# A change to a kernel

A Trainium2 kernel in raw Bass. Each change is traced through the code before it is run; then its result is given, and at the end why.

## The inputs

From the reference program:

~~~python
D_MODEL = 1024
BATCH = 1
SEQ = 256
DEPTH = 1
HEAD_DIM = 64
A_HEADS = 8
B_HEADS = 8
IDX_HEADS = 8
IDX_DIM = 64
DILATED_PATTERNS = ((128, 1), (512, 4), (2048, 16))
TOPK_MAX = 256
D_A = A_HEADS * HEAD_DIM
D_B = B_HEADS * HEAD_DIM
D_FF = ((8 * D_MODEL + 767) // 768) * 256
ROPE_THETA = 10000.0
RMS_EPS = 1e-6
BLOCK = 128
ATTN_SCALE = HEAD_DIM ** -0.5
IDX_SCALE = (IDX_DIM ** -0.5) * (IDX_HEADS ** -0.5)
IN_SPLITS = (D_A, D_A, D_A, D_B, HEAD_DIM, HEAD_DIM, IDX_HEADS * IDX_DIM, IDX_DIM, IDX_HEADS, D_MODEL, D_MODEL)
IN_OFFSETS = tuple(int(o) for o in np.cumsum(IN_SPLITS)[:-1])
D_IN = int(sum(IN_SPLITS))
MIX_WIDTH = D_MODEL
N_HEADS = (MIX_WIDTH // 2) // HEAD_DIM
N_KV_HEADS = 2
ATTN_WIDTH = N_HEADS * HEAD_DIM
KV_WIDTH = N_KV_HEADS * HEAD_DIM
CONV_CH = MIX_WIDTH - ATTN_WIDTH
CONV_GROUPS = CONV_CH // HEAD_DIM
CONV_W = 31
IN_WIDTH = ATTN_WIDTH + 2 * KV_WIDTH + 2 * CONV_CH
Q_BLOCK = 128
GRID_W = 64
ROPE_AXIS_DIM = HEAD_DIM // 2
def setup_inputs(seed=0):
    out = dict(first_inputs(seed))
    for name, value in second_inputs(seed + 1).items():
        if name != "x":
            out[name + "_2"] = value
    return out
def setup_inputs(seed=0):
    import zlib
    import numpy as np
    out = dict(_drawn_inputs(seed))
    spreads = {}
    factors = {'norm1_g_2': 3.384,
     'q_norm_g_2': 8.0,
     'k_norm_g_2': 8.0,
     'conv_b_2': 15.24,
     'conv_ln_g_2': 13.416,
     'conv_ln_b_2': 24.819,
     'norm2_g_2': 10.3,
     'final_g_2': 8.218}
    for name, (base, spread) in spreads.items():
        noise = np.random.default_rng([zlib.crc32(name.encode()), seed]).standard_normal(out[name].shape)
        drawn = base * np.exp(spread * noise) if base else spread * noise
        out[name] = __import__('jax').numpy.asarray(drawn.astype(out[name].dtype))
    for name, factor in factors.items():
        out[name] = (out[name] * factor).astype(out[name].dtype)
    return out
~~~

## The kernel

This version passes the check below. Parts that the changes do not touch are left out, as marked.

~~~python
from contextlib import ExitStack
import numpy as np
import concourse.bass as bass
from concourse import mybir
F32 = mybir.dt.float32
F32R = mybir.dt.float32r
U32 = mybir.dt.uint32
ALU = mybir.AluOpType
ACT = mybir.ActivationFunctionType
AX_X = mybir.AxisListType.X
P = 128
T = 256
TT = T // P
D = 1024
KD = D // P
HD = 64
NH = 8
FF = 2816
KF = FF // P
TOPK = 64
TAPS = 31
# ... lines 22 to 27 stand in the diff
EARLY_U = 6
PAIR_IN = 2 * 16
ETOP = 16
NGATE = 2 * KD
CC = 4
# ... lines 33 to 39 left out
GRAIN = 2048
POOL_CUTS = 4
RING = 3
GRANULES = (["qi0", "qi1", "small", "qb0", "qb1", "qa0", "qa1", "ka0", "ka1", "va0", "va1"]
# ... lines 44 to 50 stand in the diff
PARTIAL = (["qi0", "qb0", "qa0", "ka0", "va0", "wo0", "wo2"] + [f"dn{j}" for j in range(KF // 2 - 1)]
           + ["q20", "wp0", "wp2"])
READ_BY = {"qi1": ("qi", 1), "small": ("small", 1), "qb1": ("qb", 1), "qa1": ("qa", 1), "ka1": ("ka", 1),
           "va1": ("va", 1), "wo1": ("out", 1, 0), "wo3": ("out", 1, 1), f"dn{KF // 2 - 1}": ("down", 1, 1),
           "kv": ("kv2", 1), "q21": ("q2", 1), "wp1": ("out2", 1, 0), "wp3": ("out2", 1, 1)}
# ... lines 56 to 58 left out
READ_BY |= {f"conv{c}": ("conv", c) for c in range(CC)} | {f"wq{h}": ("query", h) for h in range(NH)}
# ... lines 60 to 65 left out
G_NORM, G_QK, G_TAP, G_CONV, G_KEYS = 0, 32, 160, 160 + CC * TAPS, 160 + CC * TAPS + 3 * CC
NPARAM = G_KEYS + 2 * NKEY
def constants():
# ... lines 69 to 91 left out
    c[:, C_MEAN:C_MEAN + P] = 1.0 / (CC * P)
# ... lines 93 to 96 left out
class Psum:
    POOLS = {"D": (0, 1, 2), "S": (3, 4), "T": (5, 6)}
    def __init__(self, banks, filled, emptied):
        self.banks, self.filled, self.emptied = banks, filled, emptied
        self.at, self.order, self.uses, self.turn = {}, [], [0] * 8, dict.fromkeys(self.POOLS, 0)
        self.started = 0
    def plan(self, pool, name, bank=None):
        if bank is None:
            bank = self.POOLS[pool][self.turn[pool] % len(self.POOLS[pool])]
            self.turn[pool] += 1
        self.at[name] = (bank, self.uses[bank])
        self.order.append(name)
        self.uses[bank] += 1
    def bank(self, name):
        return self.banks[self.at[name][0]]
    def start(self, pe, name, freed=None):
# ... lines 113 to 119 left out
        return self.banks[b]
    def fill(self, ins, name):
        ins.then_inc(self.filled[self.at[name][0]], 1)
    def full(self, eng, name):
        b, n = self.at[name]
        eng.wait_ge(self.filled[b], n + 1)
        return self.banks[b]
    def empty(self, ins, name):
        ins.then_inc(self.emptied[self.at[name][0]], 1)
    def copied(self, eng, name):
        b, n = self.at[name]
        eng.wait_ge(self.emptied[b], n + 1)
def units(kind):
    return [(kind, t, j) for t in range(TT) for j in range(NH // 2)]
# ... lines 134 to 137 left out
GATE_STEPS = {"A": (0, 2, 4, 6), "B": (0, 2, 4, 8), "G": ()}
# ... lines 139 to 142 left out
def nkeys(kind, t):
    return TT if kind == "G" else t + 1
def scored_after(h):
    return {0: [0], 1: []}.get(h, [h - 1]) + ([h] if h == NH - 1 else [])
def plan_psum(ps):
    def norm(i):
        for half in range(2):
            for t in range(TT):
# ... lines 151 to 158 stand in the diff
                ps.plan("D", ("gate", gate_beside(kind, s)))
            if 1 <= s < 9:
# ... lines 161 to 166 stand in the diff
        for t in range(TT):
            ps.plan("D", (block, t))
    for t in range(TT):
        ps.plan("T", ("turn", "qi", t))
    ps.plan("T", ("turn", "k"))
    for t in range(TT):
        ps.plan("D", ("qa", t))
    for t in range(TT):
        ps.plan("T", ("turn", "qb", t))
    for n in range(3):
        ps.plan("S", ("index", n))
    for t in range(TT):
        ps.plan("D", ("ka", t))
    for n in range(3, 6):
        ps.plan("S", ("index", n))
    for t in range(TT):
        ps.plan("T", ("turn", "qa", t))
    for t in range(TT):
        ps.plan("D", ("va", t))
    for t in range(TT):
        ps.plan("T", ("turn", "ka", t))
    attention("A")
    attention("B")
    for c in range(KD):
        ps.plan("D", ("up", c))
    for half in range(2):
        for t in range(TT):
            ps.plan("D", ("out", t, half))
    norm(1)
    for j in range(KF // 2):
        ps.plan("D", ("ffg", j))
        ps.plan("D", ("ffu", j))
    for t in range(TT):
        for half in range(2):
# ... lines 201 to 215 stand in the diff
        ps.plan(None, ("out2", t, 0), bank=t)
    ps.plan(None, ("var",), bank=3)
    for t in range(TT):
        ps.plan(None, ("out2", t, 1), bank=(2, 4)[t])
    norm(3)
    for h in range(NH):
        ps.plan("D", ("query", h))
        for m in scored_after(h):
            ps.plan("S", ("match", m))
    for t in range(TT):
        for half in range(2):
            ps.plan(None, ("mix", t, half), bank=(0, 1, 2, 5)[t * 2 + half])
def kernel_body(nc, x_in, stream, consts_in, params_in, norm_final, norm2_g, final_g,
                           peer_u, peer_v, out):
    with ExitStack() as ctx:
        def sb(name, shape, dt=F32):
            return ctx.enter_context(nc.sbuf_tensor(name, shape, dt))
        def sem(name):
            return ctx.enter_context(nc.semaphore(name))
# ... lines 235 to 239 left out
        raw = [at(f"raw{r}", r * GRAIN, [P, GRAIN]) for r in range(RING)]
        w_hi = [at(f"w_hi{r}", (RING + r) * GRAIN, [P, GRAIN], F32R) for r in range(RING)]
        w_lo = [at(f"w_lo{r}", (2 * RING + r) * GRAIN, [P, GRAIN], F32R) for r in range(RING)]
        m0 = 3 * RING * GRAIN
        gates = at("gates", m0, [P, NGATE, T])
        q0 = m0 + NGATE * T
        qT = {n: at(f"qT_{n}", q0 + i * D, [P, 4, T]) for i, n in enumerate(("qi", "qb", "qa", "ka"))}
        qT["q2"] = qT["qi"]
# ... lines 248 to 254 left out
        conv_in = at("conv_in", m0, [P, CC, T + 2 * PAD])
        conv_a = at("conv_a", m0 + 1144, [P, CC, T])
        conv_b = at("conv_b", m0 + 1144 + D, [P, CC, T])
# ... lines 258 to 260 left out
        tap_diag2 = at("tap_diag2", q0 + 4 * D + 512, [P, PE_TAPS - n1, P])
        tap_diag = [tap_diag1[:, i, :] for i in range(n1)] + [tap_diag2[:, i, :] for i in range(PE_TAPS - n1)]
        assert PE_TAPS - n1 <= 8
# ... lines 264 to 286 left out
        conv_p = at("conv_p", w0 + 4 * D, [P, T])
# ... lines 288 to 339 left out
        banks, double = [], {}
        for b in (0, 1, 2, (3, 4), 5, (6, 7)):
            if isinstance(b, int):
                banks.append(ctx.enter_context(nc.psum_tensor(f"bank{b}", [P, 512], F32)))
            else:
                double[b] = ctx.enter_context(nc.psum_tensor(f"bank{b[0]}_{b[1]}", [P, 1024], F32))
                banks += [double[b][:, 0:512], double[b][:, 512:1024]]
        hn_tile = [double[6, 7], double[3, 4]]
        y_bank = banks[7]
        ps = Psum(banks, filled, emptied)
        plan_psum(ps)
        weight_in = [sem(f"weight_in{r}") for r in range(RING)]
# ... lines 352 to 407 left out
        diag_done = sem("diag_done")
        share_done = sem("share_done")
        fout_done = sem("fout_done")
# ... lines 411 to 421 stand in the diff
            name = GRANULES[n]
            if name in READ_BY:
                ps.full(eng, READ_BY[name])
            else:
                eng.wait_ge(part_read, PARTIAL.index(name) + 1)
        block = ctx.enter_context(nc.Block())
        @block.sync
        def _(sp):
# ... lines 430 to 437 left out
            rounds = NGRAN // RING
            with sp.Fori(1, rounds, 1) as q:
                for r in range(RING):
                    sp.wait_ge(split_done, q * RING + (r - RING + 1))
                    sp.dma_start(raw[r][:, :], stream[bass.ds(q * RING + r, 1), :, :].rearrange("g p n -> (g p) n")).then_inc(weight_in[r], 16)
            for n in range(rounds * RING, NGRAN):
                late = n - RING - (NGRAN - LATE)
                if late < 0:
                    sp.wait_ge(split_done, n - RING + 1)
                else:
                    sp.wait_ge(late_split_done, late + 1)
                sp.dma_start(raw[n % RING][:, :], stream[n]).then_inc(weight_in[n % RING], 16)
# ... lines 450 to 456 left out
        def _(pe):
            mm = nc.tensor.matmul
            parts_read = [0]
            def mm3(out_ap, left, right, first, last, resumed=False):
                mm(out_ap, left[0], right[0], start=first, stop=False, skip_group_check=resumed)
                mm(out_ap, left[0], right[1], start=False, stop=False, skip_group_check=resumed)
                return mm(out_ap, left[1], right[0], start=False, stop=last, skip_group_check=resumed)
            def granule(name, k):
                n = GRANULES.index(name)
# ... lines 466 to 469 left out
                return [w[n % RING][:, :].rearrange("p (k n) -> p k n", k=k) for w in (w_hi, w_lo)]
            def cut(pair, *index):
                return [x[index] for x in pair]
# ... lines 473 to 494 left out
            def halves_of(fresh):
                if fresh is None:
                    return [range(KD)]
                def wait(half):
                    for t in range(TT):
                        ps.copied(pe, ("norm", fresh, t, half))
# ... lines 501 to 514 left out
            def token_part(out_ap, source, t, w, chunks, beside=False):
                for k in chunks:
                    ins = mm3(out_ap, cut(source, everything, k, slice(t * P, (t + 1) * P)), cut(w, everything, k),
                              k == 0 and not beside, k == chunks[-1], beside or chunks[0] > 0)
                return ins
            def small_cols(gname):
                n = GRANULES.index(gname)
                granule(gname, KD)
                return [w[n % RING][:, 0:KD * SMALL].rearrange("p (k n) -> p k n", k=KD) for w in (w_hi, w_lo)]
            def channels(bank, c, w, col, source, chunks, first=0, beside=False):
                for k in chunks:
                    ins = mm3(bank[:, c * T:(c + 1) * T], cut(w, everything, k - first, slice(col, col + P)),
                              cut(source, everything, k), k == first and not beside, k == chunks[-1],
                              beside or chunks[0] > first)
                return ins
            def pair(gname, name, fresh=None):
                w = granule(gname, KD)
                bank = ps.start(pe, name)
                for chunks in halves_of(fresh):
                    for c in range(2):
                        ins = channels(bank, c, w, c * P, hT, chunks, beside=c == 1)
                ps.fill(ins, name)
            def turn(source, name, n):
# ... lines 538 to 541 left out
            def turn_queries(name, b, count, tiles=range(TT)):
                for t in tiles:
                    pe.wait_ge(rotated_done, count + t)
                    turn(lambda c: rotated[:, b, t, c * P:(c + 1) * P], ("turn", name, t), 4)
# ... lines 546 to 550 left out
            turn_queries("qi", 0, 1)
            pe.wait_ge(rotated_done, 4)
            turn(lambda c: rotated[:, 1, c % 2, (c // 2) * P:(c // 2 + 1) * P], ("turn", "k"), 4)
            tokens("qa", ("qa0", "qa1"), hT)
            turn_queries("qb", 0, 5)
            def index_unit(n):
# ... lines 557 to 559 left out
                for i, h in enumerate(heads):
                    rows = slice(HD * (h % 2), HD * (h % 2) + HD)
                    ins = mm(bank[:, i * nk:(i + 1) * nk], qT["qi"][rows, h // 2, t * P:(t + 1) * P],
                             kT[rows, 0, 0:nk], start=True, stop=True)
                ps.fill(ins, ("index", n))
            for t in range(TT):
                ps.copied(pe, ("turn", "qi", t))
            ps.copied(pe, ("turn", "k"))
# ... lines 568 to 571 left out
                index_unit(n)
            turn_queries("qa", 1, 7)
            tokens("va", ("va0", "va1"), hT)
            turn_queries("ka", 0, 9)
# ... lines 576 to 585 stand in the diff
                        bank = ps.start(pe, ("scores",) + todo[s])
                        for i, h in enumerate(pair_of(j)):
                            rows = slice(HD * (h % 2), HD * (h % 2) + HD)
                            ins = mm(bank[:, i * nk:(i + 1) * nk], queries[rows, h // 2, t * P:(t + 1) * P],
                                     key_of(h)[rows, 0:nk], start=True, stop=True)
                        ps.fill(ins, ("scores",) + todo[s])
                    f = gate_beside(kind, s)
                    if f is not None:
                        pair(f"gate{f}", ("gate", f))
                    if 1 <= s < 9:
                        _, t, j = todo[s - 1]
                        nb = nkeys(kind, t)
                        pe.wait_ge(exp_done, 8 * index + s)
                        turn(lambda c: E_sb[:, (s - 1) % 2, c * P:(c + 1) * P], ("probs",) + todo[s - 1], 2 * nb)
                    if s == 7:
                        turn_y(kind, index, 0)
                    if s >= 2:
                        _, t, j = todo[s - 2]
                        nb = nkeys(kind, t)
                        ps.copied(pe, ("probs",) + todo[s - 2])
                        if j == 0 and 2 * index + t:
                            pe.wait_ge(y_emptied, 2 * index + t)
                        for i, h in enumerate(pair_of(j)):
                            for kb in range(nb):
# ... lines 610 to 619 stand in the diff
                        pe.wait_ge(tap_diag_done, 1)
                        ps.copied(pe, ("conv", 3))
                        ps.start(pe, ("taps",))
                    ins = mm(ps.bank(("taps",))[:, 0:T], tap_diag[i], conv_in[:, 3, TAPS - PE_TAPS + i:TAPS - PE_TAPS + i + T],
                             start=i == 0, stop=i == PE_TAPS - 1)
                    if i == PE_TAPS - 1:
                        ps.fill(ins, ("taps",))
            def turn_y(kind, index, t):
                pe.wait_ge(y_emptied, 2 * index + t + 1)
                turn(lambda c: y_tok[:, c * P:(c + 1) * P], ("y", kind, t), 4)
            for name in ("qa", "ka"):
                for t in range(TT):
                    ps.copied(pe, ("turn", name, t))
            for t in range(TT):
                ps.copied(pe, ("va", t))
            attention("A", 0, qT["qa"], lambda h: qT["ka"][:, h // 2, :], lambda kb, h: va[:, kb, h * HD:(h + 1) * HD])
            for t in range(TT):
                ps.copied(pe, ("turn", "qb", t))
            attention("B", 1, qT["qb"], lambda h: kT[:, 1, :], lambda kb, h: vb[:, kb, :])
            for kind in "AB":
                for t in range(TT):
                    ps.copied(pe, ("y", kind, t))
# ... lines 642 to 648 left out
            def merged_halves():
                for half in range(2):
                    for c in range(4 * half, 4 * half + 4):
                        ps.copied(pe, ("up", c))
# ... lines 653 to 657 left out
            for j in range(KF // 2):
                pair(f"ffg{j}", ("ffg", j), fresh=None if j else 1)
                pair(f"ffu{j}", ("ffu", j))
            accs = [[ps.start(pe, ("down", t, half)) for half in range(2)] for t in range(TT)]
            for j in range(KF // 2):
# ... lines 663 to 669 left out
                                      cut(w, everything, i, slice(half * 512, (half + 1) * 512)), k == 0, k == KF - 1)
                        if j == KF // 2 - 1:
                            ps.fill(ins, ("down", t, half))
# ... lines 673 to 688 stand in the diff
            for c in range(CC):
                if c % 2 == 0:
                    pe.wait_ge(conv_done, c // 2 + 1)
                ins = mm(bank[:, 0:T], mean_w, conv_a[:, c, :], start=c == 0, stop=c == CC - 1)
            ps.fill(ins, ("mean",))
            def half_sum(q, chunks):
                w = granule(f"wp{q}", KD)
# ... lines 696 to 700 left out
                if chunks[-1] == KD - 1 and q % 2 == 0:
                    partly_read(f"wp{q}", ins)
            for t in range(TT):
                ps.copied(pe, ("y", "G", t))
# ... lines 705 to 707 left out
            for c in range(CC):
                if c % 2 == 0:
                    pe.wait_ge(square_done, c // 2 + 1)
                ins = mm(bank[:, 0:T], mean_w, conv_b[:, c, :], start=c == 0, stop=c == CC - 1)
# ... lines 712 to 722 left out
            def key_scores(h):
                ps.copied(pe, ("query", h))
# ... lines 725 to 731 left out
            for h in range(NH):
                pair(f"wq{h}", ("query", h), fresh=None if h else 3)
# ... lines 734 to 764 left out
        def _(act):
            activation = nc.scalar.activation
            steps = [0]
            def settle(ins):
                steps[0] += 1
                ins.then_inc(act_step, 1)
                act.wait_ge(act_step, steps[0])
            warmed = [0]
            def warm(function):
                activation(spare[:, warmed[0]:warmed[0] + 1], consts[:, C_IOTA + 1:C_IOTA + 2], function)
                warmed[0] += 1
            def norm_sums(i):
                if i:
                    warm(ACT.Sqrt)
                for t in range(TT):
# ... lines 780 to 788 left out
                    if i == t == 0:
                        prepare("qi0", 0)
            def both_sums():
                warm(ACT.Sqrt)
# ... lines 793 to 806 left out
            def prepare(name, ahead=RING - 1):
                while prepared[0] <= min(GRANULES.index(name) + ahead, NGRAN - 1):
                    n = prepared[0]
                    act.wait_ge(weight_in[n % RING], 16 * (n // RING + 1))
                    if n >= RING:
                        was_read(act, n - RING)
                    activation(w_hi[n % RING][:, :], raw[n % RING][:, :], ACT.Copy).then_inc(high_done, 1)
                    prepared[0] += 1
# ... lines 815 to 825 left out
            def copy_turned(name, out_ap):
                bank = ps.full(act, name)
                ps.empty(activation(out_ap, bank[:, :].rearrange("p (c t) -> p c t", c=4), ACT.Copy), name)
            def index_relu(n):
                bank = ps.full(act, ("index", n))
                if n >= 2:
                    act.wait_ge(relu_used, n - 1)
                ps.empty(activation(relu[:, n % 2, :], bank[:, :], ACT.Relu), ("index", n))
# ... lines 834 to 841 stand in the diff
                        act.wait_ge(max_done, 8 * index + s + 1)
                        if s >= 2:
                            ps.full(act, ("probs",) + todo[s - 2])
                        for i, h in enumerate(pair_of(j)):
                            source = ps.bank(("scores",) + todo[s]) if kind == "G" else S_sb[:, s % 2, :]
                            ins = activation(E_sb[:, s % 2, i * nk:(i + 1) * nk], source[:, i * nk:(i + 1) * nk], ACT.Exp,
                                             bias=negmax[:, index, t, h:h + 1], scale=SCALE if kind == "G" else 1.0,
# ... lines 849 to 853 left out
                    if f is not None:
                        prepare(f"gate{f}")
# ... lines 856 to 858 left out
                    if s >= 1:
                        name = ("probs",) + todo[s - 1]
                        n = 2 * nkeys(kind, todo[s - 1][1]) * P
# ... lines 862 to 865 left out
                if kind == "B":
                    prepare("gate7", RING)
                high_of_y(kind, base, 1)
            def sigmoid_of_gates(half):
                for f in (4, 5) if half == 0 else (6, 7):
                    ps.copied(act, ("gate", f))
# ... lines 872 to 875 left out
            prepare("qb1")
            for t in range(TT):
                copy_turned(("turn", "qi", t), qT["qi"][:, :, t * P:(t + 1) * P])
            name = ("turn", "k")
            ps.empty(activation(kT[:, :, :].rearrange("p w t -> p (w t)"), ps.full(act, name)[:, :], ACT.Copy), name)
            prepare("qa1")
            for t in range(TT):
                copy_turned(("turn", "qb", t), qT["qb"][:, :, t * P:(t + 1) * P])
            for n in range(3):
                index_relu(n)
            prepare("ka1")
            for n in range(3, 6):
                index_relu(n)
            for t in range(TT):
                copy_turned(("turn", "qa", t), qT["qa"][:, :, t * P:(t + 1) * P])
            prepare("va1")
# ... lines 892 to 894 left out
            for t in range(TT):
                copy_turned(("turn", "ka", t), qT["ka"][:, :, t * P:(t + 1) * P])
# ... lines 897 to 900 left out
            for c in range(KD):
                act.wait_ge(merged_sum, c + 1)
                activation(merged_hi[:, c, :], ps.bank(("up", c))[:, 0:T], ACT.Copy).then_inc(merged_high, 1)
                if c % 2:
                    prepare(f"up{c // 2}", RING)
            prepare("wo3")
# ... lines 907 to 913 left out
            for j in range(KF // 2):
                prepare(f"ffg{j}")
# ... lines 916 to 919 left out
                prepare(f"ffu{j}")
                if j:
                    high_of_ff(j - 1)
            high_of_ff(KF // 2 - 1)
# ... lines 924 to 933 stand in the diff
                prepare("kv" if n < TT else "q21")
                bank = ps.full(act, name)
                if n >= 2:
                    act.wait_ge(head_var_done, n - 1)
                activation(relu[:, n % 2, 0:cols], bank[:, 0:cols], ACT.Square).then_inc(head_sq_done, 1)
# ... lines 939 to 948 stand in the diff
                pair = slice(2 * half, 2 * half + 2)
                activation(conv_b[:, pair, :], conv_a[:, pair, :], ACT.Square).then_inc(square_done, 1)
            warm(ACT.Sqrt)
            act.wait_ge(lvar_done, 1)
            activation(rstd_c[:, 1, :], rstd_c[:, 0, :], ACT.Sqrt).then_inc(lroot_done, 1)
            warm(ACT.Silu)
            for half in range(2):
                act.wait_ge(lnorm_done, half + 1)
                for c in range(2 * half, 2 * half + 2):
                    ins = activation(conv_b[:, c, :], conv_a[:, c, :], ACT.Silu,
                                     bias=params[:, G_CONV + 2 * CC + c:G_CONV + 2 * CC + c + 1],
                                     scale=params[:, G_CONV + CC + c:G_CONV + CC + c + 1])
# ... lines 961 to 964 left out
            prepare("wp3")
# ... lines 966 to 972 left out
            def copy_match(h):
                bank = ps.full(act, ("match", h))
                out_ap = match[:, :, :].rearrange("p (t h) n -> p t h n", t=TT)[:, :, h, :]
                activation(out_ap, bank[:, :].rearrange("p (t n) -> p t n", t=TT), ACT.Copy)\
                    .then_inc(match_done, 1 if h < NH - 1 else 1 + NH)
            for h in range(NH):
                prepare(f"wq{h}")
# ... lines 980 to 982 left out
            def expert_weights(g, b, first=False):
                act.wait_ge(experts_ready, g + 1)
                activation(c_exp[:, b, :], c_top[:, b, :], ACT.Exp, bias=c_neg[:, b, :],
# ... lines 986 to 989 left out
                for q in range(4):
                    if not first:
# ... lines 992 to 995 left out
            expert_weights(0, 0, first=True)
# ... lines 997 to 999 left out
            warm(ACT.Sqrt)
# ... lines 1001 to 1009 left out
        def _(dve):
# ... lines 1011 to 1014 left out
            def settle(ins):
                steps[0] += 1
                ins.then_inc(dve_step, 1)
                if in_loop[0]:
                    dve.wait_ge(dve_step, loop_step)
                    dve.reg_add(loop_step, loop_step, 1)
                else:
                    dve.wait_ge(dve_step, steps[0])
# ... lines 1023 to 1028 left out
            def norm_scale(i, t):
                n = TT * i + t
                dve.wait_ge(sumsq_done, n + 1)
                v.tensor_scalar(column(var, n), column(sumsq, n), 1.0 / D, EPS, ALU.mult, ALU.add).then_inc(var_done, 1)
# ... lines 1033 to 1071 left out
            def rope(source, heads, t, out_ap):
# ... lines 1073 to 1079 left out
                if out_ap.shape == (P, n):
                    return v.tensor_tensor(out_ap, source, b, ALU.add)
                return v.tensor_tensor(out_ap, row(source, 2, n), row(b, 2, n), ALU.add)
            def rope_queries(name, b, before):
                for t in range(TT):
                    bank = ps.full(dve, (name, t))
                    if before is not None:
                        ps.full(dve, before(t))
# ... lines 1088 to 1113 left out
            rope_queries("qb", 0, lambda t: ("turn", "qi", t))
            rope_queries("qa", 1, lambda t: ("turn", "k"))
            def index_sum(n):
                t, heads = IDX_UNITS[n]
                nk = (t + 1) * P
                ps.copied(dve, ("index", n))
                for i, h in enumerate(heads):
# ... lines 1121 to 1123 left out
                    else:
                        ins = v.scalar_tensor_tensor(score[:, t, 0:nk], part, wi[:, t, h:h + 1], score[:, t, 0:nk],
                                                     ALU.mult, ALU.add)
# ... lines 1127 to 1132 left out
            rope_queries("ka", 0, lambda t: ("turn", "qb", t))
            for n in range(3, 6):
                index_sum(n)
            for t in range(TT):
                nk = (t + 1) * P
                settle(v.scalar_tensor_tensor(score[:, t, 0:nk], score[:, t, 0:nk], IDX_SCALE, table(C_CAUSAL, t, T)[:, 0:nk],
                                              ALU.mult, ALU.add))
            def select_round(t):
                nk = (t + 1) * P
                settle(v.max(top8[:, :], score[:, t, 0:nk]))
                settle(v.match_replace(score[:, t, 0:nk], top8[:, :], score[:, t, 0:nk], TAKEN))
            def select_mask(t):
# ... lines 1145 to 1160 stand in the diff
                    if (tap, c) == (TAPS - 1, 1):
                        dve.wait_ge(dve_step, steps[0])
                        v.memset(flag[:, :], 0.0).then_inc(conv_done, 1)
                        dve.wait_ge(conv_done, 1)
                del my_taps[:n]
            def attention(kind, index, bias):
                todo = units(kind)
                for s in range(len(todo)):
# ... lines 1169 to 1174 stand in the diff
                        settle(v.tensor_reduce(pair, bank[:, 0:2 * nk].rearrange("p (h n) -> p h n", h=2), AX_X, ALU.max))
                        v.tensor_scalar(pair, pair, -SCALE, None, ALU.mult).then_inc(max_done, 1)
                    else:
# ... lines 1178 to 1180 left out
                        elif index:
                            dve.wait_ge(exp_done, 8 * index)
                        ps.empty(v.scalar_tensor_tensor(scaled, bank[:, 0:2 * nk].rearrange("p (h n) -> p h n", h=2), SCALE,
# ... lines 1184 to 1198 stand in the diff
                    if s == 6 and kind != "G":
                        normalise(kind, index, 0)
                    if s == 7:
                        low_of_y(kind, index, 0)
                normalise(kind, index, 1)
                if kind == "G":
                    conv_end()
                low_of_y(kind, index, 1)
            def conv_end():
# ... lines 1208 to 1215 stand in the diff
            def low_of_y(kind, index, t):
                base = 4 if kind == "B" else 0
                where = (slice(None), slice(base, base + 4), slice(t * P, (t + 1) * P))
# ... lines 1219 to 1221 left out
            def normalise(kind, index, t):
                dve.wait_ge(exp_done, 8 * index + 4 * t + 4)
                settle(v.reciprocal(rden[:, index, t, :], den[:, index, t, :]))
                dve.wait_ge(pv_done, 8 * index + 4 * t + 4)
                if index or t:
                    before = ("y", kind, 0) if t else ("y", "ABG"[index - 1], 1)
                    ps.full(dve, before)
                v.tensor_tensor(y_tok[:, :].rearrange("p (h n) -> p h n", h=NH), y_bank[:, :].rearrange("p (h n) -> p h n", h=NH),
                                each(rden[:, index, t, :], NH, HD), ALU.mult).then_inc(y_emptied, 1)
# ... lines 1231 to 1236 left out
            for c in range(KD):
# ... lines 1238 to 1243 left out
                v.tensor_tensor(bank[:, 0:T], bank[:, 0:T], other, ALU.add).then_inc(merged_sum, 1)
# ... lines 1245 to 1254 left out
            for j in range(KF // 2):
                bank = ps.full(dve, ("ffu", j))
                ps.copied(dve, ("ffg", j))
                part = full[:, j % 4, :]
                ps.empty(v.tensor_tensor(part, part, bank[:, :], ALU.mult), ("ffu", j))
                ps.copied(dve, ("ffu", j))
# ... lines 1261 to 1264 left out
            for i in range(PE_TAPS):
                ins = v.tensor_scalar(tap_diag[i], ident, tap_weight(TAPS - PE_TAPS + i, 3), None, ALU.mult)
# ... lines 1267 to 1269 left out
            first, second = slice(TT * 2, TT * 3), slice(TT * 3, TT * 4)
            dve.wait_ge(sumsq_done, TT * 4)
            v.tensor_scalar(root[:, second], sumsq[:, second], 1.0 / D, None, ALU.mult)
            settle(v.tensor_scalar(var[:, first], sumsq[:, first], 1.0 / D, EPS, ALU.mult, ALU.add))
            v.scalar_tensor_tensor(var[:, second], var[:, first], EPS, root[:, second], ALU.mult, ALU.add).then_inc(var_done, 2 * TT)
# ... lines 1275 to 1281 left out
            def head_norm(n, bank, heads):
                b = n % 2
                dve.wait_ge(head_sq_done, n + 1)
                settle(v.tensor_reduce(head_ss[:, b, 0:heads], relu[:, b, 0:heads * HD].rearrange("p (h w) -> p h w", w=HD), AX_X, ALU.add))
                v.tensor_scalar(head_var[:, b, 0:heads], head_ss[:, b, 0:heads], 1.0 / HD, EPS, ALU.mult, ALU.add).then_inc(head_var_done, 1)
# ... lines 1287 to 1292 left out
            def axial(t, heads, w, a, b):
# ... lines 1294 to 1297 left out
                    five = lambda ap: ap.rearrange("p (h g s w) -> p h g s w", g=2, s=2, w=HD // 4)[:, :, g]
                    sine = turn_tab[:, t, 2 * w + 1, :].rearrange("p (g s w) -> p g s w", g=2, s=2)[:, g]
                    ins = v.tensor_tensor(five(b), five(z)[:, :, ::-1, :], sine.unsqueeze(1).broadcast_to([P, heads, 2, HD // 4]), ALU.mult)
# ... lines 1301 to 1313 stand in the diff
                v.tensor_copy(v2[:, t, :], bank[:, 2 * HD:4 * HD])
                ins = head_norm(t, bank, 2)
                ps.empty(ins, ("kv2", t))
                ps.copied(dve, ("kv2", t))
                a, b = tmp[:, 1, 0:P], tmp[:, 1, P:2 * P]
                axial(t, 2, 1, a, b)
                pair = lambda ap: ap.rearrange("p (h w) -> p h w", h=2).unsqueeze(2).broadcast_to([P, 2, 2, HD])
                v.tensor_tensor(rotated[:, 0, t, 0:2 * P].rearrange("p (h s w) -> p h s w", h=2, s=2), pair(a), pair(b),
# ... lines 1322 to 1328 stand in the diff
                ps.empty(ins, ("q2", t))
                ps.copied(dve, ("q2", t))
                axial(t, NH, 0, rotated[:, 1, t, :], tmp[:, 1, :])
# ... lines 1332 to 1337 stand in the diff
                pair = conv_a[:, 2 * half:2 * half + 2, :]
                ins = v.tensor_tensor(pair, pair, row(bank[:, 0:T], 2, T), ALU.subtract)
                if half == 0:
# ... lines 1341 to 1343 left out
            ps.copied(dve, ("mean",))
            v.memset(flag[:, :], 0.0).then_inc(center_done, 1)
            bank = ps.full(dve, ("var",))
            ps.empty(v.tensor_scalar(rstd_c[:, 0, :], bank[:, 0:T], EPS, None, ALU.add), ("var",))
            ps.copied(dve, ("var",))
# ... lines 1349 to 1351 left out
            for half in range(2):
                pair = conv_a[:, 2 * half:2 * half + 2, :]
                v.tensor_tensor(pair, pair, row(rstd_c[:, 0, :], 2, T), ALU.mult).then_inc(lnorm_done, 1)
# ... lines 1355 to 1364 left out
            for t in range(TT):
                ps.copied(dve, ("norm", 3, t, 1))
# ... lines 1367 to 1383 left out
            def choose(g, b):
# ... lines 1385 to 1389 left out
                settle(v.tensor_tensor(square(cand[:, 0, :]), each(s_top[:, 0, :], ETOP, ETOP), row(s_top[:, 1, :], ETOP, ETOP), ALU.add))
# ... lines 1391 to 1400 left out
                for w in range(2):
                    ins = v.tensor_reduce(c_part[:, w, :], square(cand[:, w, :]), AX_X, ALU.add)
                settle(ins)
                v.scalar_tensor_tensor(expert[:, b, :], c_part[:, 0, :], float(NKEY), c_part[:, 1, :], ALU.mult,
                                       ALU.add).then_inc(experts_ready, 1)
# ... lines 1406 to 1429 left out
            def late_split(n):
                dve.wait_ge(high_done, n + 1)
                v.tensor_tensor(w_lo[n % RING][:, :], raw[n % RING][:, :], w_hi[n % RING][:, :].bitcast(F32),
# ... lines 1433 to 1447 left out
            for t, (first, end) in enumerate(((2, NH), (NH, TT * NH - 2))):
# ... lines 1449 to 1452 left out
                in_loop[0], before = True, steps[0]
                with dve.Fori(0, (end - first) // 3, 1) as q:
                    for i in range(3):
                        group(q * 3 + (first + i), (first + i) % 3, t)
                in_loop[0] = False
                steps[0] = before + (steps[0] - before) * (end - first) // 3
# ... lines 1459 to 1461 left out
            acc = hn[:, 0, :]
            for m in SHARE:
                dve.wait_ge(v_in[m], TT * NH * PAIR_IN)
                for i in range(2):
                    w, row_of_v = mixw[:, 2 * m + i:2 * m + i + 1], v_rows[2 * m + i][:, :]
                    if m == SHARE[0] and i == 0:
                        ins = v.tensor_scalar(acc, row_of_v, w, None, ALU.mult)
                    else:
                        ins = v.scalar_tensor_tensor(acc, row_of_v, w, acc, ALU.mult, ALU.add)
# ... lines 1471 to 1475 left out
            for t in range(TT):
                n = TT * 5 + t
                dve.wait_ge(sumsq_done, TT * 5 + 2 * (t + 1))
                settle(v.tensor_tensor(column(sumsq, n), final_ss[:, t, 0:1], final_ss[:, t, 1:2], ALU.add))
                v.tensor_scalar(column(var, n), column(sumsq, n), 1.0 / D, EPS, ALU.mult, ALU.add).then_inc(var_done, 1)
# ... lines 1481 to 1487 left out
        def _(pool):
# ... lines 1489 to 1495 left out
            def low_parts(begin, end):
                rounds = (end - begin) // RING
                with pool.Fori(0, rounds, 1) as q:
                    for i in range(RING):
# ... lines 1500 to 1506 stand in the diff
            for tap in range(TAPS - POOL_TAPS, TAPS):
                first = tap == TAPS - POOL_TAPS
                if not first:
                    pool.wait_ge(pool_step, done)
                nc.gpsimd.tensor_scalar(conv_p[:, :] if first else conv_m[:, :], conv_in[:, 2, tap:tap + T], tap_weight(tap, 2),
                                        None, ALU.mult).then_inc(pool_step, 1)
                done += 1
                if not first:
                    pool.wait_ge(pool_step, done)
                    nc.gpsimd.tensor_tensor(conv_p[:, :], conv_p[:, :], conv_m[:, :], ALU.add).then_inc(pool_step, 1)
                    done += 1
            low_parts(before, NGRAN - LATE)
# ... lines 1519 to 1570 left out
def kernel(**inputs):
# ... lines 1572 to 1579 left out
    for name, w in (("qi", qi), ("qb", qb), ("qa", qa), ("ka", ka), ("va", va), ("wo", a["w_out"][0]), ("wp", a["w_out_2"]),
# ... lines 1581 to 1610 left out
    for name, x in arrays.items():
        sent[f"{name}_dram"] = np.ascontiguousarray(x)
        args.append(nc.dram_tensor(f"{name}_dram", x.shape, mybir.dt.from_np(x.dtype), kind="ExternalInput").ap())
    args.append(nc.dram_tensor("out_dram", (T, D), F32, kind="ExternalOutput").ap())
# ... lines 1615 to 1617 left out
~~~

## The check

Each version is built for the chip and then run in the instruction-level simulator with its race detector on. The run must end, and the outputs must be finite and agree with the reference within bounds. A version can fail by a data race, a semaphore race, a deadlock, NaN or inf, wrong values, a read of memory that it has not written, or a refusal by the build. The simulator fills memory that was never written with NaN and refuses most reads of bytes that still belong to an earlier tile.

## Change 1, to the kernel above

~~~diff
--- before.py
+++ after.py
@@ -22,6 +22,8 @@
 PAD = (TAPS - 1) // 2
 POOL_TAPS = 17
 PE_TAPS = 28
+FIRST_TAPS = (1, 3)
+TAP_BANK = (2, 0)
 NKEY = 128
 SHARE = (2, 4, 6)
 BATCHES = 8
@@ -44,7 +46,7 @@
             + [f"gate{f}" for f in range(NGATE // 2)] + [f"up{u}" for u in range(KD // 2)]
             + [f"wo{q}" for q in range(4)]
             + [f"{n}{j}" for j in range(KF // 2) for n in ("ffg", "ffu")] + [f"dn{j}" for j in range(KF // 2)]
-            + [f"conv{c}" for c in range(CC)] + ["kv", "q20", "q21"] + [f"wp{q}" for q in range(4)]
+            + ["conv0", "conv1", "kv", "q20", "q21", "conv2", "conv3"] + [f"wp{q}" for q in range(4)]
             + [f"wq{h}" for h in range(NH)])
 NGRAN = len(GRANULES)
 LATE = 4
@@ -151,8 +153,6 @@
                 ps.plan("ST"[half], ("norm", i, t, half))
     def attention(kind):
         for s in range(len(units(kind)) + 2):
-            if kind == "G" and s == 2:
-                ps.plan("T", ("turn", "q2", 1))
             if s < 8:
                 ps.plan("S", ("scores",) + units(kind)[s])
             if gate_beside(kind, s) is not None:
@@ -161,6 +161,8 @@
                 ps.plan("T", ("probs",) + units(kind)[s - 1])
             if s == 7:
                 ps.plan("T", ("y", kind, 0))
+            if kind == "G" and s == FIRST_TAPS[0]:
+                ps.plan(None, ("taps",), bank=1)
         ps.plan("T", ("y", kind, 1))
     norm(0)
     for block in ("qi", "small", "qb"):
@@ -201,15 +203,17 @@
             n = t * 2 + half
             ps.plan(None, ("down", t, half), bank=(0, 1, 2, 3)[n])
     norm(2)
-    for c in range(CC):
-        ps.plan("D", ("conv", c))
+    for c in range(2):
+        ps.plan(None, ("conv", c), bank=c)
     for t in range(TT):
-        ps.plan("D", ("kv2", t))
+        ps.plan(None, ("kv2", t), bank=3 + t)
     for t in range(TT):
-        ps.plan("D", ("q2", t))
+        ps.plan(None, ("q2", t), bank=t)
+    for c in range(2, CC):
+        ps.plan(None, ("conv", c), bank=1 + c)
     ps.plan("T", ("turn", "k2"))
-    ps.plan("T", ("turn", "q2", 0))
-    ps.plan(None, ("taps",), bank=2)
+    for t in range(TT):
+        ps.plan("T", ("turn", "q2", t))
     attention("G")
     ps.plan(None, ("mean",), bank=3)
     for t in range(TT):
@@ -411,11 +415,11 @@
         out_done = sem("out_done")
         def tap_weight(tap, c):
             return params[:, G_TAP + c * TAPS + tap:G_TAP + c * TAPS + tap + 1]
-        def first_tap(eng, c):
-            return eng.tensor_scalar(conv_a[:, c, :], conv_in[:, c, 0:T], tap_weight(0, c),
+        def first_tap(eng, acc, c):
+            return eng.tensor_scalar(acc, conv_in[:, c, 0:T], tap_weight(0, c),
                                      params[:, G_CONV + c:G_CONV + c + 1], ALU.mult, ALU.add)
-        def next_tap(eng, acc, tap, c):
-            return eng.scalar_tensor_tensor(acc, conv_in[:, c, tap:tap + T], tap_weight(tap, c), acc, ALU.mult, ALU.add)
+        def next_tap(eng, out_ap, acc, tap, c):
+            return eng.scalar_tensor_tensor(out_ap, conv_in[:, c, tap:tap + T], tap_weight(tap, c), acc, ALU.mult, ALU.add)
         def rows_of(rows, m):
             return rows[2 * m:2 * m + 2]
         def was_read(eng, n):
@@ -576,10 +580,6 @@
             def attention(kind, index, queries, key_of, value_of):
                 todo = units(kind)
                 for s in range(len(todo) + 2):
-                    if kind == "G" and s == 2:
-                        turn_queries("q2", 1, 13, tiles=[1])
-                    if kind == "G" and s == 4:
-                        ps.copied(pe, ("turn", "q2", 1))
                     if s < len(todo):
                         _, t, j = todo[s]
                         nk = nkeys(kind, t) * P
@@ -610,10 +610,10 @@
                                 ins = mm(y_bank[:, h * HD:(h + 1) * HD], PT[:, (s - 2) % 2, (i * nb + kb) * P:(i * nb + kb + 1) * P],
                                          value_of(kb, h), start=kb == 0, stop=kb == nb - 1)
                         ins.then_inc(pv_done, 1)
-                    if kind == "G":
-                        taps(range(FIRST_TAPS + s * 2, min(FIRST_TAPS + s * 2 + 2, PE_TAPS)))
+                    if kind == "G" and s >= FIRST_TAPS[0]:
+                        first = (s - FIRST_TAPS[0]) * FIRST_TAPS[1]
+                        taps(range(first, PE_TAPS if s == len(todo) + 1 else first + FIRST_TAPS[1]))
                 turn_y(kind, index, 1)
-            FIRST_TAPS = PE_TAPS - 2 * (len(units("G")) + 2)
             def taps(steps):
                 for i in steps:
                     if i == 0:
@@ -673,16 +673,18 @@
                 if j < KF // 2 - 1:
                     partly_read(f"dn{j}", ins)
             normed_turn(2)
-            for c in range(CC):
+            for c in range(2):
                 pair(f"conv{c}", ("conv", c), fresh=None if c else 2)
             tokens("kv2", ("kv",), hT, T)
             tokens("q2", ("q20", "q21"), hT)
+            for c in range(2, CC):
+                pair(f"conv{c}", ("conv", c))
             pe.wait_ge(rotated_done, 12)
             turn(lambda c: rotated[:, 0, c % 2, (c // 2) * P:(c // 2 + 1) * P], ("turn", "k2"), 4)
-            turn_queries("q2", 1, 13, tiles=[0])
-            taps(range(0, FIRST_TAPS))
+            turn_queries("q2", 1, 13)
             ps.copied(pe, ("turn", "k2"))
-            ps.copied(pe, ("turn", "q2", 0))
+            for t in range(TT):
+                ps.copied(pe, ("turn", "q2", t))
             attention("G", 2, qT["q2"], lambda h: kT[:, h // 4, :], lambda kb, h: v2[:, kb, (h // 4) * HD:(h // 4 + 1) * HD])
             keep_warm(BRIDGE["mean"])
             bank = ps.start(pe, ("mean",))
@@ -834,8 +836,6 @@
             def attention(kind, index, base):
                 todo = units(kind)
                 for s in range(len(todo) + 1):
-                    if kind == "G" and s == 2:
-                        copy_turned(("turn", "q2", 1), qT["q2"][:, :, P:T])
                     if s < len(todo):
                         _, t, j = todo[s]
                         nk = nkeys(kind, t) * P
@@ -924,10 +924,12 @@
             prepare(f"dn{KF // 2 - 1}")
             both_sums()
             high_of_norm(2)
-            for c in range(CC):
+            def gate_of_conv(c):
                 prepare(f"conv{c}")
                 bank = ps.full(act, ("conv", c))
                 activation(conv_b[:, c, :], bank[:, T:2 * T], ACT.Sigmoid).then_inc(conv_sig, 1)
+            gate_of_conv(0)
+            gate_of_conv(1)
             for n in range(2 * TT):
                 t = n % TT
                 name, cols = (("kv2", t), 2 * HD) if n < TT else (("q2", t), NH * HD)
@@ -939,10 +941,14 @@
                 act.wait_ge(head_var_done, n + 1)
                 nh = cols // HD
                 activation(head_root[:, n % 2, 0:nh], head_var[:, n % 2, 0:nh], ACT.Sqrt).then_inc(head_root_done, 1)
-            prepare("q21", RING)
+            gate_of_conv(2)
+            gate_of_conv(3)
+            warm(ACT.Exp)
+            prepare("conv3", RING)
             name = ("turn", "k2")
             ps.empty(activation(kT[:, :, :].rearrange("p w t -> p (w t)"), ps.full(act, name)[:, :], ACT.Copy), name)
-            copy_turned(("turn", "q2", 0), qT["q2"][:, :, 0:P])
+            for t in range(TT):
+                copy_turned(("turn", "q2", t), qT["q2"][:, :, t * P:(t + 1) * P])
             attention("G", 2, 0)
             for half in range(2):
                 act.wait_ge(center_done, half + 1)
@@ -1145,16 +1151,20 @@
                 nk = (t + 1) * P
                 settle(v.tensor_scalar(selected[:, t, 0:nk], score[:, t, 0:nk], TAKEN / 2, MASKED, ALU.is_gt, ALU.mult))
                 settle(v.tensor_tensor(selected[:, t, 0:nk], selected[:, t, 0:nk], table(C_CAUSAL, t, T)[:, 0:nk], ALU.add))
-            my_taps = [(tap, c) for tap in range(TAPS) for c in range(2)]
+            lead = 8
+            my_taps = [(tap, 0) for tap in range(lead)]
+            my_taps += [x for tap in range(TAPS) for x in ((tap, 1), (tap + lead, 0)) if x[0] < TAPS]
             my_taps += [(tap, c) for tap in range(TAPS) for c in (2, 3) if tap < TAPS - (POOL_TAPS if c == 2 else PE_TAPS)]
             at_step = {}
+            def acc(c):
+                return banks[TAP_BANK[c // 2]][:, (c % 2) * T:(c % 2 + 1) * T]
             def conv_taps(n):
                 for tap, c in my_taps[:n]:
                     if tap == 0:
-                        ins = first_tap(v, c)
+                        ins = first_tap(v, acc(c), c)
                     else:
                         dve.wait_ge(dve_step, at_step[c])
-                        ins = next_tap(v, conv_a[:, c, :], tap, c)
+                        ins = next_tap(v, conv_a[:, c, :] if tap == TAPS - 1 else acc(c), acc(c), tap, c)
                     steps[0] += 1
                     at_step[c] = steps[0]
                     ins.then_inc(dve_step, 1)
@@ -1169,6 +1179,8 @@
                     _, t, j = todo[s]
                     nk = nkeys(kind, t) * P
                     name = ("scores",) + todo[s]
+                    if s == 6 and kind == "G":
+                        normalise(kind, index, 0)
                     bank = ps.full(dve, name)
                     pair = negmax[:, index, t, pair_of(j)[0]:pair_of(j)[1] + 1:2]
                     if kind == "G":
@@ -1184,15 +1196,13 @@
                                                         row(bias(t)[:, 0:nk], 2, nk), ALU.mult, ALU.add), name)
                         ps.copied(dve, name)
                         v.tensor_reduce(pair, scaled, AX_X, ALU.max, negate=True).then_inc(max_done, 1)
-                    if s == 6 and kind == "G":
-                        normalise(kind, index, 0)
                     if kind == "A":
                         for _ in range(TOPK // 8 // (NH // 2)):
                             select_round(s // 4)
                         if s % 4 == 3:
                             select_mask(s // 4)
                     if kind == "G":
-                        conv_taps(4)
+                        conv_taps(6)
                         dve.wait_ge(exp_done, 8 * index + s + 1)
                         ps.empty(v.memset(flag[:, :], 0.0), name)
                         ps.copied(dve, name)
@@ -1208,8 +1218,9 @@
                 conv_taps(len(my_taps))
                 dve.wait_ge(dve_step, steps[0])
                 dve.wait_ge(pool_step, 2 * POOL_TAPS - 1)
-                v.tensor_tensor(conv_a[:, 2, :], conv_a[:, 2, :], conv_p[:, :], ALU.add)
+                v.tensor_tensor(conv_a[:, 2, :], acc(2), conv_p[:, :], ALU.add)
                 bank = ps.full(dve, ("taps",))
+                settle(v.tensor_copy(conv_a[:, 3, :], acc(3)))
                 ps.empty(v.tensor_tensor(conv_a[:, 3, :], conv_a[:, 3, :], bank[:, 0:T], ALU.add), ("taps",))
                 ps.copied(dve, ("taps",))
                 v.memset(flag[:, :], 0.0).then_inc(conv_done, 1)
@@ -1301,13 +1312,15 @@
                 settle(ins)
             settle(v.memset(conv_in[:, :, 0:PAD], 0.0))
             settle(v.memset(conv_in[:, :, PAD + T:], 0.0))
-            for c in range(CC):
+            def conv_input(c):
                 bank = ps.full(dve, ("conv", c))
                 dve.wait_ge(conv_sig, c + 1)
                 ps.empty(v.tensor_tensor(conv_in[:, c, PAD:PAD + T], bank[:, 0:T], conv_b[:, c, :], ALU.mult), ("conv", c))
                 ps.copied(dve, ("conv", c))
-                if c:
-                    conv_taps(11)
+            conv_input(0)
+            conv_taps(lead)
+            conv_input(1)
+            conv_taps(8)
             for t in range(TT):
                 bank = ps.full(dve, ("kv2", t))
                 dve.wait_ge(head_sq_done, t + 1)
@@ -1322,7 +1335,7 @@
                                 ALU.add).then_inc(rotated_done, 1)
                 rotated_count[0] += 1
                 dve.wait_ge(rotated_done, rotated_count[0])
-                conv_taps(3)
+                conv_taps(6)
             for t in range(TT):
                 bank = ps.full(dve, ("q2", t))
                 ins = head_norm(TT + t, bank, NH)
@@ -1332,6 +1345,9 @@
                 v.tensor_tensor(rotated[:, 1, t, :], rotated[:, 1, t, :], tmp[:, 1, :], ALU.add).then_inc(rotated_done, 1)
                 rotated_count[0] += 1
                 dve.wait_ge(rotated_done, rotated_count[0])
+            for c in range(2, CC):
+                conv_input(c)
+                conv_taps(4)
             attention("G", 2, None)
             bank = ps.full(dve, ("mean",))
             for half in range(2):
@@ -1500,7 +1516,7 @@
                         low_part(q * RING + (begin + i), (begin + i) % RING)
                 for n in range(begin + rounds * RING, end):
                     low_part(n, n % RING)
-            before = GRANULES.index("wp2") + 1
+            before = GRANULES.index("conv3") + 1
             low_parts(0, before)
             ps.copied(pool, ("conv", 2))
             done = 0
~~~

### Trace

1. Hunks in order.
 - Constants: `FIRST_TAPS = (1, 3)`, `TAP_BANK = (2, 0)`.
 - `GRANULES`: kv, q20, q21 move between conv1 and conv2.
 - `plan_psum`: q2 turns before G; taps to bank 1; conv0/1 to banks 0/1, kv2 to 3/4, q2 to 0/1, conv2/3 to 3/4.
 - `first_tap`/`next_tap` take an explicit accumulator and output.
 - PE: reordered projections; taps three per step from s=1.
 - ACT: `gate_of_conv` split around the head norms, one more `warm(ACT.Exp)`, both q2 copies before G.
 - DVE: `acc(c)` in PSUM banks 2 and 0; `my_taps` with lead 8; `normalise` earlier at s=6; 6 taps per step; `conv_end` reads `acc`; `conv_input` split.
 - Pool: `before` becomes conv3 + 1.

2. Does the plan order equal the PE order? Plan: conv0, conv1, kv2 0/1, q2 0/1, conv2, conv3, k2, q2 turns 0/1, then G. The PE issues `pair` conv0, conv1, `tokens("kv2")`, `tokens("q2")`, conv2, conv3, `turn` k2, `turn_queries("q2", 1, 13)`. In G at s=1 both have scores 1, probs 0, then taps. They match. Tap indices: s=1 gives 0..2, s=5 gives 12..14, s=8 gives 21..23, s=9 gives 24..27. All 28 occur once, so `stop` and the fill arrive. T still gets 3 turns, 8 probs and 2 y entries, so its later parity stands.

3. Granules. Count: 11 + 8 + 4 + 4 + 22 + 11 = 60, so conv0=60, conv1=61, kv=62, q20=63, q21=64, conv2=65, conv3=66, wp0..3=67..70, wq=71..78, NGRAN=79. ACT trips through `was_read(n - 3)`:
 - `prepare("conv0")` reaches kv, which needs dn10, thus ("down",1,1) full.
 - `prepare("conv1")` reaches q20, needing conv0 full.
 - n=0 `prepare("kv")` reaches q21, needing conv1 full.
 - n=2 `prepare("q21")` reaches conv3, needing kv2 1 full and q20 partly read. The PE can start q2 because q20 and q21 are prepared already.
 - `gate_of_conv(2)` reaches wp0, needing q2 1 full; `gate_of_conv(3)` reaches wp1, needing conv2 full; `prepare("conv3", RING)` reaches wp2, needing conv3 full, before any G work on ACT.
 Each needed fill lies earlier on the PE than anything blocked by that prepare. `PARTIAL` keeps its relative order (dn, q20, wp).

4. Does the Pool stall the ring? It splits through 66, then waits on `ps.copied(pool, ("conv", 2))`. Raw loads for 67, 68, 69 need splits of 64, 65, 66, all done. Granule 70 needs split 67, after the Pool taps; those depend only on conv2's emptying by DVE. `low_parts(67, 75)`: two rounds, then 73 and 74. 67 % 3 = 1, the same residue as the old 70, so slots agree. wp low parts now come after the Pool taps, but the PE wants them only after mean. No cycle here.

5. Bank waits on the PE. q2 0 and q2 1 need conv0 and conv1 emptied. DVE does `conv_input(0)`, 8 taps, `conv_input(1)`, which needs `conv_sig` 2; ACT raises it before the kv2 squares. kv2 sits in 3/4, independent of q2. conv2/conv3 need kv2 0/1 emptied, attached to `head_norm`'s last instruction, which follows `head_sq_done` and so ACT's read. DVE then runs the q2 loop before `conv_input(2)`; ACT raises `conv_sig` 3 after q2's roots. Closed.

6. Tap list. c=0: 8 + 23 = 31 entries; c=1: 31; c=2: 14; c=3: 3; total 79. The first `conv_taps(8)` takes only channel 0, whose input exists. The second 8 follow `conv_input(1)`. By the end of kv2, 8+8+12 = 28; after conv2 and conv3, 36; eight G steps of 6 cover the other 43. Entry 63, the first of channel 2, falls in G step 4, after `conv_input(2)`. Each later tap waits `at_step[c]`. (30,0) precedes (30,1), and the `conv_done` memset follows `dve.wait_ge(dve_step, steps[0])`.

7. Is the PSUM accumulator legal? `next_tap` reads conv_in (SBUF) and `acc` (PSUM), writing F32. The Trainium skill's PSUM page allows one PSUM tensor input per VectorE instruction and 4-byte writes; both hold. In `conv_end`, `acc(2)` pairs with conv_p in SBUF, and `acc(3)` is copied to conv_a first, settled, before the add with the taps bank. That copy avoids two PSUM inputs.

8. Bank collisions for `acc`. Bank 2 last held ("down",1,0); DVE's first tap follows conv0's fill, which follows norm 2, built from the down sums. From conv0 to mean no printed plan puts a matmul in bank 2. Bank 0 held q2 0; DVE waits on `ps.copied(dve, ("q2", t))`, and ACT's read ended before `head_sq_done`. The taps matmuls are in bank 1, scores 3/4, probs and y 5/6, PV 7. Who frees bank 0 for ("out2",0,0)? `ps.start` does not count `acc`, so the question is real. The PE waits `conv_done` 2 inside mean, issued earlier in its stream; that increment follows `ps.copied(dve, ("taps",))` after the `acc` reads. Bank 2's out2 comes later still. `keep_warm(BRIDGE["mean"])` runs before that wait and its target is left out.

9. `normalise` at s=6 now precedes scores 6. It needs exp_done 20 (units 0..3) and pv_done 20, issued at PE s=5. PE s=5 needs scores bank use from s=3, exp of unit 4, and ACT's probs copy of unit 3: all served by DVE steps up to 5. PE unit 4 at s=6 waits `y_emptied` 5, which this normalise gives. No loop.

10. Names and regions. `acc = hn[:, 0, :]` rebinds the function name in the same scope, but after every `conv_taps` and `conv_end` call. `FIRST_TAPS` has lost its local assignment in the PE body, so the global is found. conv_in, conv_a and conv_b end at m0 + 3192, below q0 = m0 + 4096, so q2's earlier copy does not touch them. The PE waits both q2 copies before G. The width of `spare`, one column more consumed by `warm`, is left out.

11. Semaphores: `emptied[3]` and `emptied[4]` for kv2, conv and scores are raised by DVE alone in order; `filled` by the PE alone. rotated_done 12, 13, 14 keep their DVE order.

12. No printed line gives a fault. The riskiest new access is `acc(2)`/`acc(3)` in bank 0 against out2, closed by mean's `pe.wait_ge(conv_done, c // 2 + 1)`. Hidden remain the keep_warm bank and the spare width. The forecast is that the version will pass.

Verdict before the run: it passes the check (chance of passing: 77 in 100).

### Result

The version passed the check.

## Why change 1 passed

A near version deadlocked:

~~~text
DeadlockException: Deadlock detected!
simulate(): machine quiescent with 19 timeline(s) still parked — deadlock:
  core 0 I-3720: parked on SemWait { wait: SyncWait { sync_type: semaphore, id: 131, ant_name: Some("rotated_done"), wait_mode: sem_ge_imm, wait_value: Some(14), wait_reg: None }, receive_overhead_ns: 12 }
  core 0 I-5299: parked on SemWait { wait: SyncWait { sync_type: semaphore, id: 151, ant_name: Some("head_var_done"), wait_mode: sem_ge_imm, wait_value: Some(4), wait_reg: None }, receive_overhead_ns: 8 }
[cut]
~~~

From that version to this one:

~~~diff
--- before.py
+++ after.py
@@ -1346,5 +1346,6 @@
                 rotated_count[0] += 1
                 dve.wait_ge(rotated_done, rotated_count[0])
-                conv_input(2 + t)
+            for c in range(2, CC):
+                conv_input(c)
                 conv_taps(4)
             attention("G", 2, None)
~~~

The riskiest place is the DVE and ACT interlock around the second query tile. In its fourth trip (n=3), ACT runs `act.wait_ge(head_var_done, n + 1)`, that is 4, before it reaches `gate_of_conv(2)`, which raises `conv_sig` to 3. DVE raises `head_var_done` to 4 in `head_norm` for that tile, and `conv_input(2)` waits for `conv_sig` 3. DVE must therefore raise `head_var_done` to 4, in the second q2 tile, before `conv_input(2)`. In this version `for c in range(2, CC):` follows the q2 loop, so it does.

The near version had `conv_input(2 + t)` inside the loop. After tile 0, DVE waited for `conv_sig` 3, ACT waited for `head_var_done` 4, and neither could move. I-5299, likely ACT's, is parked on exactly that value. I-3720 is parked on `rotated_done` 14, likely the PE's `turn_queries("q2", 1, 13)` for tile 1, whose rotation DVE had not reached. The PE was past its conv2 and conv3 projections by then, so `conv_sig`, and not the matmul, was missing; DVE's own wait is in the cut part.

The deciding rule comes from the code: a wait placed in an engine's stream must not precede the increment that its partner needs first.

On a chip. No chip run of this version is shown, and a pass in the simulator leaves that open.

The trace in hindsight. The forecast was right. Step 5 decided it: "DVE then runs the q2 loop before `conv_input(2)`; ACT raises `conv_sig` 3 after q2's roots" is the order that the near version broke. Recounted: conv0 at granule 60 and NGRAN 79, 79 tap entries with 36 done before G, `exp_done` 20 and `y_emptied` 5 all hold. Step 8 left the bank of `keep_warm(BRIDGE["mean"])` open and step 10 the width of `spare`; both rested on left-out lines, and the result settles the first for the simulator only.

To carry over. When work for one stage is interleaved into another stage's loop on one engine, list what the partner engine must receive from the loop's later trips before it raises the semaphore that the inserted work waits on.
